# A change to a kernel

A Trainium2 kernel in raw Bass. Each change is traced through the code before it is run; then its result is given, and at the end why.

## The inputs

From the reference program:

~~~python
D_MODEL = 1024
BATCH = 1
SEQ = 128
DEPTH = 1
DEC_BATCH = 1
DEC_SEQ = 1024
PAST_LEN = 128
GRID_W = 64
ML_HEADS = 4
ML_DK = 128
ML_DV = 128
ML_WIDTH = ML_HEADS * ML_DV
HG_HEADS = 4
HG_DK = 128
HG_DV = 128
HG_WIDTH = HG_HEADS * HG_DV
AT_HEADS = 8
AT_KV_HEADS = 2
AT_GROUP = AT_HEADS // AT_KV_HEADS
AT_HD = 64
AT_WIDTH = AT_HEADS * AT_HD
N_BRANCH = 3
BRANCH_W = ML_WIDTH
FFN_HIDDEN = -(-8 * D_MODEL // (3 * 256)) * 256
CHUNK = 64
Q_BLOCK = 128
ROPE_THETA = 10000.0
EPS = 1e-6
IN_SIZES = (ML_HEADS * ML_DK, ML_HEADS * ML_DK, ML_WIDTH, ML_WIDTH, 2 * 2 * ML_HEADS,
            HG_HEADS * HG_DK, 2 * HG_HEADS * HG_DK, HG_WIDTH, HG_WIDTH,
            AT_HEADS * AT_HD, AT_KV_HEADS * AT_HD, AT_KV_HEADS * AT_HD, N_BRANCH * D_MODEL)
IN_COLS = 2 * ML_HEADS * ML_DK + 2 * ML_WIDTH + 4 * ML_HEADS + 3 * HG_HEADS * HG_DK + 2 * HG_WIDTH + (AT_HEADS + 2 * AT_KV_HEADS) * AT_HD + N_BRANCH * D_MODEL
~~~

The reference program's inputs, by name, type and shape:

~~~text
x_prompt: float32 [1, 128, 1024]
x_sample: float32 [1, 1024, 1024]
c: float32 [1, 1024]
cache_k: float32 [1, 1, 128, 2, 64]
cache_v: float32 [1, 1, 128, 2, 64]
state_ml_C: float32 [1, 1, 2, 4, 128, 128]
state_ml_n: float32 [1, 1, 2, 4, 128]
state_ml_m: float32 [1, 1, 2, 4]
state_hg_S: float32 [1, 1, 2, 4, 128, 128]
c_ctx: float32 [1024]
w_ada: float32 [1, 1024, 6144]
b_ada: float32 [1, 6144]
norm1_g: float32 [1, 1024]
norm2_g: float32 [1, 1024]
w_in: float32 [1, 1024, 8464]
ml_gate_b: float32 [1, 2, 2, 4]
ml_norm_g: float32 [1, 512]
hg_lb_logits: float32 [1, 2, 512]
hg_norm_g: float32 [1, 512]
q_norm_g: float32 [1, 64]
k_norm_g: float32 [1, 64]
w_branch: float32 [1, 3, 512, 1024]
w_out: float32 [1, 1024, 1024]
w_ffn_in: float32 [1, 1024, 5632]
w_ffn_out: float32 [1, 2816, 1024]
final_g: float32 [1024]
~~~

## The kernel

This version passes the check below. Parts that the changes do not touch are left out, as marked.

~~~python
from contextlib import ExitStack
import concourse.bass as bass
import numpy as np
from concourse import mybir
F32 = mybir.dt.float32
F32R = mybir.dt.float32r
I32 = mybir.dt.int32
BF16 = mybir.dt.bfloat16
ALU = mybir.AluOpType
ACT = mybir.ActivationFunctionType
AX = mybir.AxisListType
P = 128
D = 1024
KD = D // P
CTX, LAT = 128, 1024
T = CTX + LAT
NT = T // P
TH = T // 3
HT = T // 2
AW = HT + 64
# ... lines 21 to 28 left out
NP = NH // 2
# ... lines 30 to 44 left out
def three_passes(pe, out, lhs, rhs, first, last, onto=False):
    for n, (a, b) in enumerate(HL):
        mm = pe.matmul(out, lhs[a], rhs[b], start=first and n == 0, stop=last and n == 2, skip_group_check=onto)
    return mm
# ... lines 49 to 59 left out
    def sb(self, name, shape, dt=F32):
        return self.stack.enter_context(self.nc.sbuf_tensor(f"{self.tag}_{name}", shape, dt))
# ... lines 62 to 69 left out
        self.eng, self.sem, self.n = eng, sem, 0
# ... lines 71 to 92 left out
def columns(v, link, g, cols, n, done, lo=0, hi=KD):
    b0 = 24 * n
    cols = cols.rearrange("p (t v) -> p t v", v=2)
    shift, scale = slice(lo, hi), slice(KD + lo, KD + hi)
# ... lines 97 to 101 left out
def front(nc, g):
    io, ps = g.io, g.ps
# ... lines 104 to 108 left out
    with Phase(nc, "prj") as ph:
# ... lines 110 to 122 left out
        junk = stage[:, 1024:2048]
        mg = ph.sb("mg", [P, NT, 2, GR])
        rows = ph.sb("rows", [80, P])
        sig = ph.sb("sig", [P, 16])
        ss, ms, rstd, half = (ph.sb(n, [P, NT]) for n in ("ss", "ms", "rstd", "half"))
# ... lines 128 to 133 left out
        KH = KD // 2
# ... lines 135 to 266 left out
        def _(pe):
            def turn(n):
                gi_, k = n // KD, n % KD
                t0, nt = GROUPS[gi_]
                if k == 0:
                    pe.wait_ge(xs_done, t0 + nt)
                if gi_ == 2:
                    bank = 4 + n % 2
                    if k < 2:
                        pe.wait_ge(row_done, 3 + k)
                    else:
                        pe.wait_ge(h_full, nth(2, k - 2))
                else:
                    bank = n % 4
                    if n >= 4:
                        pe.wait_ge(turn_ev, n - 3)
                for i in range(nt):
                    mm = pe.transpose(ps[:, bank, i * P:(i + 1) * P], xt[:, t0 + i, k * P:(k + 1) * P], g.ident[:])
                mm.then_inc(turned, 1)
# ... lines 286 to 300 left out
            def tile(b, i):
# ... lines 302 to 304 left out
                bank = n % 6
# ... lines 306 to 418 left out
        def _(act):
# ... lines 420 to 447 left out
            def put_tok(b, i):
                n = NT * b + i
                slot = n % 6
                bank = BANK0[i] if b == 0 else (n - NT) % 6
# ... lines 452 to 529 left out
        def _(v):
# ... lines 531 to 538 left out
            def scale(n):
# ... lines 540 to 655 left out
class Fill:
    def __init__(self, nc, hs, g, rows):
        sb = lambda name, shape, dt=F32: hs.enter_context(nc.sbuf_tensor(f"fill_{name}", shape, dt))
# ... lines 659 to 674 left out
        self.hi, self.lo, self.mm, self.ev = (sem(n) for n in ("hi", "lo", "mm", "ev"))
        self.g, self.rows, self.count = g, rows, len(rows)
        self.tiles = self.count + 2
        self.at = {"PE": 0, "ACT": 0, "DVE": 0, "SP": 0}
        self.pending = None
    def _next(self, who, n, most):
        lo = self.at[who]
        self.at[who] = min(lo + n, most)
        return range(lo, self.at[who])
    def bank(self, u):
# ... lines 685 to 701 left out
    def half(self, pe, b):
# ... lines 703 to 747 left out
def mlstm(nc, g):
    io, ps = g.io, g.ps
    V1 = DK + 1
    SC, TR, CA, CB, YT, CT = range(6)
    OUT = (4, 0, 4)
    with Phase(nc, "mls") as ph:
# ... lines 754 to 764 left out
        cols = ph.sb("cols", [P, NT, 4])
# ... lines 766 to 768 left out
        sq = ph.sb("sq", [P, 3, P])
        ss, ms, rstd, half = (ph.sb(n, [P, NT]) for n in ("ss", "ms", "rstd", "half"))
# ... lines 771 to 838 left out
                gp.wait_ge(sem["ms"], h + 1)
                gp.tensor_tensor(rstd[:], ms[:], half[:], ALU.pow).then_inc(sem["rstd"], 1)
            gp.wait_ge(sem["cout"], 32 * HEADS)
        @block.tensor
        def _(pe):
# ... lines 844 to 868 left out
            def out(h, n):
# ... lines 870 to 872 left out
                for d in range(2):
                    for j in range(3):
                        t = 3 * n + j
                        c = slice(t * P, t * P + P)
                        to = ps[:, OUT[n] + d, j * V1:j * V1 + V1]
# ... lines 878 to 904 left out
                pe.wait_ge(sem["cols"], 3 * h + 2)
# ... lines 906 to 924 left out
        def _(act):
# ... lines 926 to 929 left out
                act.activation(acol[:], c6[:, :, 0:2], ACT.Copy).then_inc(sem["cols"], 1)
                act.activation(cols[:], c6[:, :, 2:6], ACT.Exp).then_inc(sem["cols"], 1)
# ... lines 932 to 934 left out
                act.activation(decb[s][:], decb[s][:], ACT.Exp).then_inc(sem["cols"], 1)
                act.wait_ge(sem["cols"], 3 * h + 1)
# ... lines 937 to 946 left out
            def work(h):
# ... lines 948 to 959 left out
                    act.activation(sq[:], y[:, 3 * n:3 * n + 3, :], ACT.Square).then_inc(sem["sq"], 1)
# ... lines 961 to 963 left out
                act.activation(ms[:], ss[:], ACT.Copy, bias=EPS, scale=1.0 / DK).then_inc(sem["ms"], 1)
# ... lines 965 to 972 left out
                act.activation(yt[:].rearrange("p (a n) -> p a n", a=3), ps[:, CA:CA + 3, 0:TH], ACT.Copy,
                               scale=gn[s][:, 0:1]).then_inc(sem["yte"], 1)
# ... lines 975 to 998 left out
                        v.wait_ge(sem["cols"], 3 * h + 3)
# ... lines 1000 to 1051 left out
                    v.wait_ge(sem["sq"], 3 * h + n + 1)
                    if h and n == 0:
                        v.wait_ge(sem["ms"], h)
                    v.tensor_reduce(ss[:, three], sq[:], AX.X, ALU.add).then_inc(sem["ss"], 1)
                fill.split(v, 2)
                v.wait_ge(sem["rstd"], h + 1)
# ... lines 1058 to 1065 left out
def hgrn(nc, g):
    io, ps = g.io, g.ps
    LEVELS = 8
    OUT = (4, 5, 6)
    with Phase(nc, "hgr") as ph:
# ... lines 1071 to 1082 left out
        sq = tot[1][:, 0, 0:TH].rearrange("p (j c) -> p j c", j=3)
        ss, ms, rstd, half = (ph.sb(n, [P, NT]) for n in ("ss", "ms", "rstd", "half"))
# ... lines 1085 to 1091 left out
        def taken(l, d):
# ... lines 1093 to 1129 left out
        def _(gp):
            gp.memset(half[:], -0.5).then_inc(sem["const"], 1)
            gp.memset(ad[:], 0.0).then_inc(sem["const"], 1)
            for h in range(HEADS):
# ... lines 1134 to 1140 left out
                for n in range(3):
                    three = slice(3 * n, 3 * n + 3)
                    gp.wait_ge(sem["ms"], 3 * h + n + 1)
                    gp.tensor_tensor(rstd[:, three], ms[:, three], half[:, three], ALU.pow).then_inc(sem["rstd"], 1)
            gp.wait_ge(sem["cout"], 32 * HEADS)
        @block.tensor
        def _(pe):
            def level(h, l, dirs=(0, 1)):
                s = h % 2
                for d in dirs:
                    bank = 2 * (l % 2) + d
                    if l == 1:
                        pe.wait_ge(sem["ini"], 2 * h + d + 1)
                    if l >= 2:
                        pe.wait_ge(sem["upd"], 14 * h + 2 * (l - 2) + d + 1)
                        pe.wait_ge(sem["pc"], 12 * h + taken(l - 2, d))
# ... lines 1157 to 1171 left out
            def work(h):
# ... lines 1173 to 1191 left out
                for d in range(2):
# ... lines 1193 to 1198 left out
                    for t in range(NT):
                        bank, col = 2 + 2 * d + t // 5, t % 5 * 64
# ... lines 1201 to 1205 left out
                def turn(m):
                    n, d = m // 2, m % 2
                    first = 3 * n if d == 0 else 6 - 3 * n
                    if m < 2:
                        pe.wait_ge(sem["upd"], 14 * h + 12 + d + 1)
                        pe.wait_ge(sem["far"], 4 * h + 2)
                    else:
                        pe.wait_ge(sem["kte"], 6 * h + m - 1)
                    for j in range(3):
                        c = slice((first + j) * P, (first + j) * P + P)
                        mm = pe.transpose(ps[:, m % 2, j * P:j * P + P], kp[:, d, c], g.ident[:])
                    mm.then_inc(sem["ktm"], 1)
# ... lines 1218 to 1263 left out
        def _(act):
            def retain(h):
# ... lines 1266 to 1268 left out
                act.activation(kp[:], hf[:], ACT.Sigmoid, scale=-1.0).then_inc(sem["gates"], 1)
                act.activation(tot[0][:], hf[:], ACT.Sigmoid).then_inc(sem["gates"], 1)
            def work(h):
                s = h % 2
                fill.store(act, 5)
                for d in range(2):
                    act.wait_ge(sem["lmm"], 16 * h + 12 + d + 1)
                    kb, qb = far_order(d)
                    for half_ in range(2):
                        at, to = 64 * half_ + 32 * kb, 64 * half_ + 32 * qb
# ... lines 1279 to 1282 left out
                for d in range(2):
                    act.wait_ge(sem["lmm"], 16 * h + 14 + d + 1)
                    kb, qb = far_order(d)
                    rows, to = slice(64 * kb, 64 * kb + 64), slice(64 * qb, 64 * qb + 64)
# ... lines 1287 to 1303 left out
                for n in range(3):
                    act.wait_ge(sem["omm"], 3 * h + n + 1)
                    act.activation(sq.rearrange("p j c -> p (j c)"), ps[:, OUT[n], 0:TH], ACT.Square).then_inc(sem["sq"], 1)
                    act.wait_ge(sem["ss"], 3 * h + n + 1)
                    act.activation(ms[:, 3 * n:3 * n + 3], ss[:, 3 * n:3 * n + 3], ACT.Copy, bias=EPS, scale=1.0 / DK
                                   ).then_inc(sem["ms"], 1)
# ... lines 1310 to 1327 left out
        def _(v):
# ... lines 1329 to 1337 left out
            def work(h):
# ... lines 1339 to 1395 left out
                for n in range(3):
                    three = slice(3 * n, 3 * n + 3)
                    v.wait_ge(sem["sq"], 3 * h + n + 1)
                    if h:
                        v.wait_ge(sem["ms"], 3 * h - 2 + n)
                    v.tensor_reduce(ss[:, three], sq, AX.X, ALU.add).then_inc(sem["ss"], 1)
# ... lines 1402 to 1405 left out
                for n in range(3):
                    three = slice(3 * n, 3 * n + 3)
                    v.wait_ge(sem["rstd"], 3 * h + n + 1)
# ... lines 1409 to 1422 left out
def attention(nc, g):
    io, ps = g.io, g.ps
# ... lines 1425 to 1430 left out
    with Phase(nc, "att") as ph:
# ... lines 1432 to 1468 left out
        use = lambda i, k: 2 + 5 * i + k
        branch_unit = lambda u: (4 * (u // 12) + u % 4, u % 12 // 4)
        @block.sync
        def _(sp):
# ... lines 1473 to 1479 left out
            with nc.allow_non_contiguous_dma(reason="rows of 64 values"):
# ... lines 1481 to 1488 left out
                for kv in range(KV):
                    src = g.tok_dram[:, C_AV + kv * HD:C_AV + kv * HD + HD]
                    sp.dma_start(va[:, 0:8, kv, 0:HD], src[CTX:T, :].rearrange("(t p) v -> p t v", p=P)).then_inc(sem["kv"], 16)
                    sp.dma_start(va[:, 9, kv, 0:HD], src[0:CTX, :]).then_inc(sem["kv"], 16)
# ... lines 1493 to 1496 left out
            sp.dma_start(g.outs["k"], kn[:, 0].rearrange("p h d -> p (h d)")).then_inc(sem["kout"], 16)
            sp.dma_start(g.outs["v"], g.tok_dram[0:CTX, C_AV:C_AV + KV * HD]).then_inc(sem["kout"], 16)
# ... lines 1499 to 1509 left out
        def _(gp):
# ... lines 1511 to 1514 left out
            gp.tensor_tensor(krs[:], kms[:], khalf[:], ALU.pow).then_inc(sem["kpow"], 1)
            gp.wait_ge(sem["qd"], 3)
            gp.tensor_tensor(qrs[:], qms[:], khalf[:, 0:AH], ALU.pow).then_inc(sem["qpow"], 1)
            def rope(n):
                gp.wait_ge(sem["qd"], 4 * n + 4 + 3)
                gp.tensor_tensor(qrs[:], qms[:], khalf[:, 0:AH], ALU.pow).then_inc(sem["qpow"], 1)
# ... lines 1521 to 1543 left out
        def _(pe):
# ... lines 1545 to 1569 left out
            for part in range(2):
                rows = (P, H1)[part]
# ... lines 1572 to 1640 left out
            def group(i, kv, more):
# ... lines 1642 to 1644 left out
                if more:
                    if kv == 0:
                        pe.wait_ge(sem["part"], 2 * i + 2)
                    else:
                        pe.wait_ge(sem["part"], 2 * i + 3)
# ... lines 1650 to 1667 left out
            pe.wait_ge(sem["part"], 1)
# ... lines 1669 to 1684 left out
        def _(act):
# ... lines 1686 to 1711 left out
            for n in range(12):
                act.wait_ge(sem["ktm"], n + 1)
                part, kv, (t0, nt) = n // 6, n // 3 % 2, ((0, 4), (4, 4), (8, 2))[n % 3]
                rows = (P, H1)[part]
                act.activation(kt[part][0:rows, kv, t0 * P:(t0 + nt) * P], ps[0:rows, n % 6, 0:nt * P], ACT.Copy).then_inc(sem["kte"], 1)
# ... lines 1717 to 1722 left out
            for c in range(AH):
                act.activation(prc[:, c * P:c * P + P], ps[:, 4 + c // G, c % G * P:c % G * P + P], ACT.Exp,
                               bias=mxc[:, c:c + 1], scale=QS).then_inc(sem["cex"], 1)
# ... lines 1726 to 1743 left out
            def group(i, kv, more):
# ... lines 1745 to 1747 left out
                for j in range(NT):
                    act.wait_ge(sem["s2"], 9 * n + j + 1)
                    act.wait_ge(sem["pv"], 9 * n + j + 1)
                    act.activation(pt[j % 3][:], ps[:, ST + j % 3, :], ACT.Exp, scale=QS).then_inc(sem["ex"], 1)
# ... lines 1752 to 1783 left out
        def _(v):
# ... lines 1785 to 1860 left out
            split(0, sem["part"])
            split(1, sem["part"])
# ... lines 1863 to 1894 left out
            def tile(i, more, more2):
                for kv in range(KV):
                    if more:
# ... lines 1898 to 1902 left out
                        split(kv, sem["part"])
# ... lines 1904 to 1921 left out
def branch_tile(pe, ps, t, ws, y, banks=None, thirds=range(3)):
# ... lines 1923 to 1931 left out
def tail(nc, g):
    io, ps = g.io, g.ps
    KB, NB = 4, 3
    KH = KD // 2
    BL = 512
    with Phase(nc, "tail") as ph:
        wide = g.zb[:, 0:8 * T].rearrange("p (k t) -> p k t", t=T)
        wide_f = g.zf[:, 0:8 * T].rearrange("p (k t) -> p k t", t=T)
        ys = [None, g.ys0[:], wide]
        spare, spare_f = g.ys0[:].rearrange("p k t -> p (k t)"), g.yf[:].rearrange("p t d -> p (t d)")
# ... lines 1942 to 1944 left out
        wo = [[spare[:, 2 * D * k + D * n:2 * D * k + D * n + D] for n in range(2)] for k in range(4)]
        wo += [[g.wt[:, 2 * n + (k - 4) // 2, k % 2 * D:k % 2 * D + D] for n in range(2)] for k in range(4, KD)]
        bg = [g.xf[:, i, :] for i in range(4)]
        part = [g.xf[:, 4 + i, :] for i in range(2)]
# ... lines 1949 to 1954 stand in the diff
        halves = lambda x, ks, a: x.rearrange("p k (v a n) -> p k v a n", a=2, n=64)[:, ks, :, a, :]
        LOW, HIGH = slice(0, KH), slice(KH, KD)
# ... lines 1957 to 1964 left out
        blocks = [spare[:, KH * HT * n:KH * HT * n + KH * HT] for n in range(4)]
# ... lines 1966 to 1969 left out
        slot = {n: freer[:, 5 * D + D * i:6 * D + D * i] for i, n in enumerate(EARLY)}
        slot_f = {n: free[:, 5 * D + D * i:6 * D + D * i] for i, n in enumerate(EARLY)}
# ... lines 1972 to 1995 left out
        t2_w = [x_flat[:, BL * p:BL * p + BL] for p in range(NP)]
        o_w = [[freer[:, 5 * D:6 * D], freer[:, 6 * D:7 * D]], [g.zb[:, 9 * D:10 * D], g.zb[:, 10 * D:11 * D]],
               [flat_wt[:, 0:D], flat_wt[:, D:2 * D]]]
        a_w = [[freer[:, 7 * D:7 * D + AW], freer[:, 7 * D + AW:7 * D + 2 * AW]],
               [freer[:, 8 * D + 256:8 * D + 256 + AW], flat_wt[:, WT0 + D:WT0 + D + AW]],
               [flat_wt[:, 2 * D:2 * D + AW], flat_wt[:, 2 * D + AW:2 * D + 2 * AW]]]
        p1 = [flat_wtf[:, 3328 + BL * r:3328 + BL * r + BL] for r in range(2)] + [g.hole[:, BL * r:BL * r + BL] for r in range(2)]
        p7 = [x_flat[:, BL * r:BL * r + BL] for r in range(4)]
        y = [free[:, D * r:D * r + D] for r in range(4)] + [x_flat[:, 2 * D + D * r:3 * D + D * r] for r in range(4)]
        y += [free[:, 4 * D:5 * D]]
        g2, g2p, fg = (x_flat[:, D * n:D * n + D] for n in (6, 7, 8))
        tmp, junk = flat_wtf[:, 7552:7552 + BL], free[:, 5 * D + BL:6 * D]
        CX = 8
# ... lines 2009 to 2014 stand in the diff
                return t2_w[p]
            return (wrow[p], wrow[NP + p], None, wrow[p][:, BL:D], wrow[p][:, 0:BL], wrow[NP + p][:, 0:BL],
                    wrow[NP + p][:, BL:D])[n]
# ... lines 2018 to 2020 left out
            return sum(32 if i < 2 * NP else 16 for i in range(u % 4, u + 1, 4))
        def sums_of(u):
# ... lines 2023 to 2029 stand in the diff
        done_in = [ph.sem(f"done_in{i}") for i in range(2)]
        bg_in = [ph.sem(f"bg_in{i}") for i in range(4)]
# ... lines 2032 to 2035 left out
        mm_done, taken, bg_sig, summed, m_hi, m_lo = (ph.sem(n) for n in ("mm_done", "taken", "bg_sig", "summed", "m_hi", "m_lo"))
# ... lines 2037 to 2049 left out
        p1_mm, p1_kept, ctx_mm, last_mm = (ph.sem(n) for n in ("p1_mm", "p1_kept", "ctx_mm", "last_mm"))
        took, scaled_y, added, c_in = (ph.sem(n) for n in ("took", "scaled_y", "added", "c_in"))
        ctx_in, low_in, high_in = (ph.sem(n) for n in ("ctx_in", "low_in", "high_in"))
        y_sq, y_mean, y_rstd, y_done = (ph.sem(n) for n in ("y_sq", "y_mean", "y_rstd", "y_done"))
        y_out = ph.sem("y_out")
        APART = (6, 7, 2)
# ... lines 2056 to 2066 stand in the diff
            def stored(i):
                if i >= 2:
                    sp.wait_ge(taken, place[0, i - 2] + 1)
# ... lines 2070 to 2111 left out
            sp.wait_ge(m_lo, KD)
# ... lines 2113 to 2141 left out
            def operand(u):
                n, p = divmod(u, NP)
                at, k = PRODUCTS[n][0], k_in[u % 4]
# ... lines 2145 to 2148 left out
                        sp.wait_ge(a_out[n], 32 * NP)
                    r = (NP * (3, 5)[n] + p) * P
                    sp.dma_start(raw_operand(u)[:, 0, :], g.a_dram[r:r + P, 0:64]).then_inc(k, 16)
# ... lines 2152 to 2172 stand in the diff
                sp.wait_ge(a_out[e], 32 * NP - 32)
            weight_row(0)
            operand(0)
# ... lines 2176 to 2188 left out
            for u in range(4, NU):
# ... lines 2190 to 2194 left out
                if u == 7:
                    sp.dma_start(g2p, g.gate_rows[0, D:2 * D].partition_broadcast(P)).then_inc(c_in, 16)
                    sp.dma_start(g2, g.gate_rows[1, D:2 * D].partition_broadcast(P)).then_inc(c_in, 16)
                    sp.dma_start(fg, io["final_g"].partition_broadcast(P)).then_inc(c_in, 16)
                if u == 10:
# ... lines 2200 to 2203 left out
                    residual_in(CX, ctx_in)
# ... lines 2205 to 2208 left out
                if u in (37, 38, 39, 40):
                    residual_in(u - 33, high_in)
                if u == 42:
# ... lines 2212 to 2219 stand in the diff
            gp.memset(half[:], -0.5).then_inc(pool, 1)
            for n in range(8 * NB):
                if n >= 4:
                    gp.wait_ge(taken, n - 3)
                r = (8 * GATES[n][0] + GATES[n][1]) * P
                gp.dma_start(bg[n % 4], g.bg_dram[r:r + P, :]).then_inc(bg_in[n % 4], 16)
            for i in range(NT):
                gp.wait_ge(squared, i + 1)
                gp.tensor_scalar(ms[:, i:i + 1], ss[:, i:i + 1], 1.0 / D, EPS, ALU.mult, ALU.add).then_inc(pool, 1)
                gp.wait_ge(pool, i + 2)
                gp.tensor_tensor(rstd[:, i:i + 1], ms[:, i:i + 1], half[:], ALU.pow).then_inc(rstd_done, 1)
# ... lines 2231 to 2252 left out
            def inverse(i, early, late, n):
                gp.wait_ge(y_sq, late)
                gp.wait_ge(y_mean, early)
                gp.tensor_tensor(ms[:, i:i + 1], ms[:, i:i + 1], sq[:, n:n + 1], ALU.add).then_inc(pool, 1)
                gp.wait_ge(pool, NT + 1 + (1 if i == CX else i - 2 if i >= 4 else i + 6))
                gp.tensor_tensor(rstd[:, i:i + 1], ms[:, i:i + 1], half[:], ALU.pow).then_inc(y_rstd, 1)
            for p in range(NP):
                gp.wait_ge(k_lo, 2 * p + 1)
                low, up = wrow[p][:, 0:BL], wrow[p][:, BL:D]
                gp.tensor_tensor(low, up, low, ALU.subtract).then_inc(t_done, 1)
            for p in range(NP):
# ... lines 2264 to 2267 left out
                low, up, other = wrow[p][:, 0:BL], wrow[p][:, BL:D], wrow[r][:, BL:D]
                gp.tensor_tensor(t2_w[p], other, low, ALU.subtract).then_inc(t_done, 1)
                gp.tensor_tensor(up, other, up, ALU.subtract).then_inc(t_done, 1)
            inverse(CX, 1, 2, 2 * CX + 1)
            for p in range(NP):
                low = wrow[NP + p][:, 0:BL]
                gp.wait_ge(k_lo, 2 * (NP + p) + 1)
                gp.wait_ge(t_done, NP + 2 * p + 1)
# ... lines 2276 to 2283 stand in the diff
                act.wait_ge(y_in[k], 16)
                act.activation(ys[n][:, k, :], ys[n][:, KB + k, :].bitcast(F32), ACT.Copy).then_inc(y_hi, 1)
            def weight_hi(n, s):
                act.wait_ge(w_in[s], 16)
                act.wait_ge(mm_done, 4 + 4 * s)
                act.activation(w[0][s], raw[s], ACT.Copy).then_inc(w_hi, 1)
            def out_hi(k):
                act.wait_ge(wo_in[k % 4], 16 * (k // 4) + 16)
                act.wait_ge(mm_done, 8 if k < 4 else 12 if k < 6 else 16)
# ... lines 2293 to 2298 stand in the diff
                act.wait_ge(bg_in[m % 4], 16 * (m // 4) + 16)
                act.activation(bg[m % 4], bg[m % 4], ACT.Sigmoid).then_inc(bg_sig, 1)
            for n in (1, 2):
                for t in range(8):
                    if t < 4 if n == 1 else t >= 4:
                        gate(place[0, t])
                    gate(place[n, t])
# ... lines 2306 to 2310 left out
                    else:
                        if t < 4:
# ... lines 2313 to 2319 stand in the diff
            out_hi(7)
            for k in range(3, KD):
                merged_hi(k)
            def square(i):
# ... lines 2324 to 2326 left out
                act.activation(xs[i % 2], x1[i % 2], ACT.Square, accum_out=ss[:, i:i + 1]).then_inc(squared, 1)
            def normed(i):
                act.wait_ge(rstd_done, i + 1)
                act.activation(xs[i % 2], x1[i % 2], ACT.Copy, scale=rstd[:, i:i + 1]).then_inc(xs_done, 1)
            def modulated(i):
# ... lines 2332 to 2336 left out
                for k in range(KD):
                    to = hm[i % 2][:, k, :] if k < KH else wide_f[:, k, i * P:i * P + P]
# ... lines 2339 to 2414 left out
            for n in range(6):
                act.wait_ge(mm, first_index(n, 1))
# ... lines 2417 to 2437 left out
            def operand_hi(u):
# ... lines 2439 to 2446 left out
                act.activation(o_w[e][0][:, 0:wide_w], raw_weight(u), ACT.Copy).then_inc(k_hi, 1)
                act.wait_ge(k_in[u % 4], loads_of(u))
                act.activation(in_units(a_w[e][0])[:, lo:, :], raw_operand(u)[:, lo:, :], ACT.Copy).then_inc(k_hi, 1)
# ... lines 2450 to 2452 left out
            def square_y(i, h, at, n, early=0):
                act.wait_ge(added, at)
                if n > 1:
                    act.wait_ge(y_sq, n - 1)
                act.activation(junk, y[i][:, BL * h:BL * h + BL], ACT.Square, scale=1.0 / 32.0,
                               accum_out=sq[:, 2 * i + h:2 * i + h + 1]).then_inc(y_sq, 1)
                if early:
                    act.wait_ge(y_sq, n)
                    act.activation(ms[:, i:i + 1], sq[:, 2 * i + h:2 * i + h + 1], ACT.Copy, bias=EPS).then_inc(y_mean, 1)
# ... lines 2462 to 2472 left out
            for u in range(2, NU):
# ... lines 2474 to 2479 left out
                if u == 26:
                    square_y(CX, 0, 1, 1, 1)
                if u == 27:
                    square_y(CX, 1, 2, 2)
                if 28 <= u < 32:
                    square_y(u - 28, 0, u - 28 + 3, u - 28 + 3, 1)
                if u in (60, 62, 64, 66):
                    r = (u - 60) // 2
# ... lines 2488 to 2495 stand in the diff
            def branch_lo(n, k):
                x = ys[n]
# ... lines 2498 to 2501 left out
                v.tensor_tensor(w[1][s], raw[s], w[0][s].bitcast(F32), ALU.subtract).then_inc(w_lo, 1)
            def out_lo(k):
# ... lines 2504 to 2510 stand in the diff
            for n in (1, 2):
                for t in range(8):
                    if n == 2 and t == 0:
                        weight_lo(2, 1)
                    m = place[n, t]
                    into = g.merged[:, t, :]
                    if t < 4 if n == 1 else t >= 4:
                        at = place[0, t]
                        v.wait_ge(done_in[t % 2], 16 * (t // 2) + 16)
                        v.wait_ge(bg_sig, at + 1)
                        if n == 1:
                            v.tensor_tensor(into, done[t % 2], bg[at % 4], ALU.mult).then_inc(taken, 1)
                        else:
                            link(v.tensor_tensor(done[t % 2], done[t % 2], bg[at % 4], ALU.mult))
                            v.tensor_tensor(into, into, done[t % 2], ALU.add).then_inc(taken, 1)
                    v.wait_ge(mm_done, 8 * (n - 1) + t + 1)
                    v.wait_ge(bg_sig, m + 1)
                    to, by = (x.rearrange("p (a n) -> p a n", a=3) for x in (into if n == 1 and t >= 4 else part[t % 2], bg[m % 4]))
                    if n == 1 and t == 2:
                        v.tensor_tensor(to[:, 0:2], ps[:, APART[0]:APART[0] + 2, 0:TH], by[:, 0:2], ALU.mult)
# ... lines 2531 to 2543 stand in the diff
                        if t == 6:
                            weight_lo(n + 1, 0)
                    else:
                        if t < 4:
# ... lines 2548 to 2554 stand in the diff
            for k in range(3, KD):
                merged_lo(k)
            v.wait_ge(g_in, 32)
            v.wait_ge(m_lo, KD)
# ... lines 2559 to 2604 left out
            def second_sum(j, q, at):
                v.wait_ge(mm, at)
                v.wait_ge(u1_done, 2 * j + q + 1)
                v.tensor_tensor(u2[q], u1[q], ps[:, BANK[3][q], 0:width(q)], ALU.add).then_inc(u2_done, 1)
            def up_second(j, q, at):
                v.wait_ge(mm, at)
                v.wait_ge(u2_done, 2 * j + q + 1)
                v.tensor_tensor(u2[q], u2[q], ps[:, BANK[4][q], 0:width(q)], ALU.add).then_inc(v_done, 1)
# ... lines 2613 to 2627 left out
            def weights_first():
                r = raw[0]
                v.wait_ge(f_in[0], 16)
                v.tensor_tensor(slot_f[4][:, BL:2 * BL], block_of(r, A21), block_of(r, A22), ALU.add).then_inc(f_sum, 1)
                v.wait_ge(f_sum, 1)
                v.tensor_tensor(slot_f[1][:, BL:2 * BL], slot_f[4][:, BL:2 * BL], block_of(r, A11), ALU.subtract).then_inc(f_sum, 1)
                v.tensor_tensor(slot_f[3][:, BL:2 * BL], block_of(r, A11), block_of(r, A21), ALU.subtract).then_inc(f_sum, 1)
# ... lines 2635 to 2660 left out
            first_sum(0, 0, first_index(1, 0))
            second_sum(0, 0, first_index(3, 0))
            ffn_lo(6, s4_first, 7)
            up_second(0, 0, first_index(4, 0))
# ... lines 2665 to 2669 left out
            up_first(0, 0, first_index(5, 0), 0)
            later_lo("t2", 1)
            later_lo("b21", 1)
            gate_second(0, 0, first_index(6, 0), 0)
# ... lines 2674 to 2687 stand in the diff
            ffn_lo(4, source(4, 1), 12)
            gate_second(0, 1, first_index(6, 1), 0)
            ffn_lo(5, source(5, 1), 13)
            def operand_lo(u):
                n = u // NP
                e, wide_w, lo = u % 3, D if n < 2 else BL, 0 if n < 2 else 2
                v.wait_ge(k_hi, 2 * u + 1)
                v.tensor_tensor(o_w[e][1][:, 0:wide_w], raw_weight(u), o_w[e][0][:, 0:wide_w].bitcast(F32), ALU.subtract).then_inc(k_lo, 1)
# ... lines 2696 to 2698 left out
                v.tensor_tensor(in_units(a_w[e][1])[:, lo:, :], raw_operand(u)[:, lo:, :], in_units(a_w[e][0])[:, lo:, :].bitcast(F32),
                                ALU.subtract).then_inc(k_lo, 1)
            def gate_in(i, h, src, by, at, n, bank=True):
                v.tensor_tensor(tmp, src, by[:, BL * h:BL * h + BL], ALU.mult).then_inc(took if bank else scaled_y, 1)
                v.wait_ge(took if bank else scaled_y, at)
                part = y[i][:, BL * h:BL * h + BL]
                v.tensor_tensor(part, part, tmp, ALU.add).then_inc(added, 1)
                v.wait_ge(added, n)
            def norm(i, at):
                v.wait_ge(y_rstd, at)
                v.scalar_tensor_tensor(out=y[i], in0=y[i], scalar=rstd[:, i:i + 1], in1=fg,
                                       op0=ALU.mult, op1=ALU.mult).then_inc(y_done, 1)
# ... lines 2711 to 2748 left out
            for u in range(2, NU):
# ... lines 2750 to 2763 left out
                if u in (35, 36):
                    v.wait_ge(k_mm, 3 * NP)
                    v.wait_ge(p1_kept, 4)
                    for r in (2 * u - 70, 2 * u - 69):
                        v.tensor_tensor(p1[r], p1[r], ps[:, Y[r], :], ALU.add).then_inc(took, 1)
                if 37 <= u < 41:
                    r = u - 37
                    v.wait_ge(took, 10)
                    gate_in(r, 1, p1[r], g2, r + 1, 7 + r, False)
                if u in (46, 47):
                    v.wait_ge(k_mm, 4 * NP)
                    v.wait_ge(t_done, 4 * NP)
                    for r in (2 * u - 92, 2 * u - 91):
                        v.tensor_tensor(p7[r], p1[r], ps[:, X[r], :], ALU.add).then_inc(took, 1)
                if 48 <= u < 52:
                    r = u - 48
                    v.wait_ge(high_in, 128)
                    gate_in(4 + r, 0, p1[r], g2, 5 + r, 11 + r, False)
                if u in (57, 59, 61, 63):
                    r = (u - 57) // 2
                    v.wait_ge(k_mm, 5 * NP)
                    v.wait_ge(took, 14)
                    v.tensor_tensor(p7[r], p7[r], ps[:, Y[r], :], ALU.add).then_inc(took, 1)
                    v.wait_ge(took, 15 + r)
                    gate_in(4 + r, 1, p7[r], g2, 9 + r, 15 + r, False)
                if 68 <= u < 72:
                    r = u - 68
                    v.wait_ge(k_mm, 6 * NP)
                    gate_in(4 + r, 0, ps[:, X[r], :], g2, 19 + r, 19 + r)
                if u >= 73:
                    norm(u - 69, u - 71)
# ... lines 2795 to 2806 stand in the diff
        def _(pe):
            for m in range(16):
# ... lines 2809 to 2813 left out
                if m == 0:
                    pe.sem_inc(mm_done, 1)
                    continue
                if m == 2:
                    branch_tile(pe, ps, t, [x[s] for x in w], ys[n], APART, range(2))
                    pe.wait_ge(taken, place[1, 0] + 1)
                    branch_tile(pe, ps, t, [x[s] for x in w], ys[n], APART, range(2, 3)).then_inc(mm_done, 1)
                    continue
                if m > 2:
                    pe.wait_ge(taken, place[1 + (m - 2) // 8, (m - 2) % 8] + 1)
                branch_tile(pe, ps, t, [x[s] for x in w], ys[n]).then_inc(mm_done, 1)
            def turn(i):
                pe.wait_ge(xs_done, i + 1)
                if i >= 2:
                    pe.wait_ge(scaled, i - 1)
                for k in range(KD):
                    ins = pe.transpose(ps[:, 4 + 2 * (i % 2) + k // 4, k % 4 * P:k % 4 * P + P], xs[i % 2][:, k * P:k * P + P],
                                       g.ident[:])
# ... lines 2832 to 2838 stand in the diff
                if i == NT - 1 and k in (3, 5):
                    ins.then_inc(wo_used, 1)
            pe.wait_ge(taken, place[2, 6] + 1)
            for k in range(KD):
                pe.wait_ge(m_lo, k + 1)
                pe.wait_ge(wo_lo, k + 1)
                out(0, k)
                if k == 0:
                    pe.wait_ge(taken, 8 * NB)
                out(1, k)
            for i in range(2, NT):
# ... lines 2850 to 2859 stand in the diff
                ws = [x.rearrange("p (k n) -> p k n", k=KH) for x in weight_hi_lo[n]]
                for k in range(KH):
                    ins = three_passes(pe, ps[:, BANK[n][q], 0:width(q)], [x[:, k, :] for x in ws],
# ... lines 2863 to 2867 left out
            for q in range(2):
                for n in range(7):
# ... lines 2870 to 2880 left out
                    if q == 0 and n == 3:
                        turn(NT - 1)
# ... lines 2883 to 2890 left out
                        product(n, q)
            with pe.Fori(0, 10) as i:
# ... lines 2893 to 2902 stand in the diff
                    ins = rows(u, -1, u == 0, u == 2 * NP - 1, False, 6 + c, BL * c)
                return ins
            FREE_X = {1: (p1_kept, 1), 2: None, 3: (took, 3), 4: (took, 7), 5: (took, 11), 6: (took, 15)}
            def unit(u):
                n, p = divmod(u, NP)
                onto = PRODUCTS[n][2]
# ... lines 2909 to 2916 left out
                for r in range(4):
                    if p == 0 and FREE_X.get(n):
                        sem, at = FREE_X[n]
                        pe.wait_ge(sem, at + r)
                    if u == 2 * NP and r >= 2:
                        pe.wait_ge(took, r - 1)
                    ins = rows(u, r, p == 0 and not onto, p == NP - 1, onto)
# ... lines 2924 to 2928 left out
                        pe.wait_ge(c_done, 2 * NH - 1)
                    ins = context(u)
# ... lines 2931 to 2941 stand in the diff
def build(nc, io, outs):
    with ExitStack() as stack:
        g = Core()
        g.io, g.outs = io, outs
# ... lines 2946 to 2956 left out
        sb = lambda n, s, d=F32: stack.enter_context(nc.sbuf_tensor(n, s, d))
        g.ps = stack.enter_context(nc.psum_tensor("ps", [P, 8, 512], F32))
# ... lines 2959 to 2985 left out
        with nc.sbuf_tensor("merged", [P, KD, T], F32) as g.merged:
# ... lines 2987 to 2993 left out
        g.zb = sb("zb", [P, 9 * T + D], F32R)
# ... lines 2995 to 2999 left out
def lay_out(i):
    w_in = np.asarray(i["w_in"])[0]
    o = {}
    at = {}
# ... lines 3004 to 3006 left out
        at[name] = w_in[:, pos:pos + n]
# ... lines 3008 to 3011 left out
    last = np.concatenate([at["ak"], at["av"], at["mg"]], axis=1)
# ... lines 3013 to 3063 left out
def kernel(**inputs):
# ... lines 3065 to 3070 left out
    outs = {name: nc.dram_tensor(f"out_{name}", shape, F32, kind="ExternalOutput").ap() for name, shape in OUTS}
    build(nc, io, outs)
    r = run_bass_kernel_spmd(nc, [arrays], core_ids=[0]).results[0]
    y_prompt, y_sample, k, v, ml_s, ml_m, hg_s = (np.asarray(r[f"out_{name}"]) for name, _ in OUTS)
# ... lines 3075 to 3079 left out
~~~

## The check

Each version is built for the chip and then run in the instruction-level simulator with its race detector on. The run must end, and the outputs must be finite and agree with the reference within bounds. A version can fail by a data race, a semaphore race, a deadlock, NaN or inf, wrong values, a read of memory that it has not written, or a refusal by the build. The simulator fills memory that was never written with NaN and refuses most reads of bytes that still belong to an earlier tile.

## Change 1, to the kernel above

~~~diff
--- before.py
+++ after.py
@@ -1949,6 +1949,8 @@
         done = [g.xf[:, 6 + i, :] for i in range(2)]
         g1 = g.zf[:, 8 * T:8 * T + 2 * D].rearrange("p (a n) -> p a n", a=2)
         h = [wide, g.xb]
+        first_hi = [spare[:, 8 * D:9 * D], g.zb[:, 8 * T + 2 * D:9 * T + D]]
+        first_tile = lambda i: first_hi[0][:, i * P:i * P + P] if i < NT - 1 else first_hi[1]
         free, freer = g.merged[:].rearrange("p k t -> p (k t)"), g.mergedr
         x1, xs = ([free[:, (2 * n + i) * D:(2 * n + i + 1) * D] for i in range(2)] for n in range(2))
         hm = [x.rearrange("p (k n) -> p k n", k=KD) for x in (free[:, 4 * D:5 * D], g.hole[:])]
@@ -2009,6 +2011,7 @@
         X, Y = (0, 1, 2, 3), (4, 5, 6, 7)
         PRODUCTS = ((0, X, False), (2, X, True), (1, Y, False), (3, X, False), (4, Y, False), (5, X, True), (6, Y, True))
         NU = 7 * NP
+        ENDS = (slice(0, BL // 2), slice(BL // 2, BL))
         def raw_weight(u):
             n, p = divmod(u, NP)
             if n == 2:
@@ -2023,7 +2026,7 @@
             n, p = divmod(u, NP)
             return {2: NP + 2 * p + 1, 3: NP + 2 * p + 2, 4: p + 1, 5: 3 * NP + p + 1}.get(n, 0)
         ss, ms, rstd = (ph.sb(n, [P, NT]) for n in ("ss", "ms", "rstd"))
-        sq = ph.sb("sq", [P, 2 * NT])
+        sq = ph.sb("sq", [P, 2 * NT + 1])
         half = ph.sb("half", [P, 1])
         y_in = [ph.sem(f"y_in{k}") for k in range(KB)]
         w_in = [ph.sem(f"w_in{i}") for i in range(2)]
@@ -2056,11 +2059,20 @@
         GATES = [(n, t) for t in range(4) for n in range(2)] + [(1, t) for t in range(4, 8)]
         GATES += [(2, t) for t in range(4)] + [(n, t) for t in range(4, 8) for n in (0, 2)]
         place = {x: i for i, x in enumerate(GATES)}
-        def turn_in(i):
-            return {2: 0}.get(i, i - 1)
+        TURNS = {(2, 5): 0, (3, 1): 1, (3, 6): 2} | {(i, 5): i - 1 for i in range(4, NT)}
         def first_index(n, q):
             return 7 * q + n + 1
         FIRST_LO = {0: 1, 1: 2, 2: 5, 3: 3, 4: 4, 5: 6, 6: 7}
+        def rows_of(i):
+            if i == CX:
+                return 0, 64
+            v = 1 + 2 * (i % 4)
+            return v * P + 64 * (i // 4), (v + 1) * P + 64 * (i // 4)
+        def put_rows(eng, i, at, n):
+            r, to = rows_of(i)[n], 64 * (1 - n if i == CX else n)
+            eng.wait_ge(y_done, at)
+            dst = g.outs["y_prompt"][r:r + 64, :] if i == CX else g.outs["y_sample"][r - CTX:r - CTX + 64, :]
+            eng.dma_start(dst, y[i][to:to + 64, :]).then_inc(y_out, 16)
         block = ph.block()
         @block.sync
         def _(sp):
@@ -2152,21 +2164,13 @@
                 lo = 1 if n < 2 else 2
                 r = (NP * at + p) * P
                 sp.dma_start(raw_operand(u)[:, lo:, :], in_units(g.a_dram[r:r + P, 64 * lo - 64:HT])).then_inc(k, 16)
-            def rows_of(i):
-                if i == CX:
-                    return 0, 64
-                v = 1 + 2 * (i % 4)
-                return v * P + 64 * (i // 4), (v + 1) * P + 64 * (i // 4)
             def residual_in(i, sem):
                 for n, r in enumerate(rows_of(i)):
                     at = 64 * (1 - n if i == CX else n)
                     sp.dma_start(y[i][at:at + 64, :], g.x1_dram[r:r + 64, :]).then_inc(sem, 16)
             def put_y(i, at):
-                sp.wait_ge(y_done, at)
-                for n, r in enumerate(rows_of(i)):
-                    to = 64 * (1 - n if i == CX else n)
-                    dst = g.outs["y_prompt"][r:r + 64, :] if i == CX else g.outs["y_sample"][r - CTX:r - CTX + 64, :]
-                    sp.dma_start(dst, y[i][to:to + 64, :]).then_inc(y_out, 16)
+                for n in range(2):
+                    put_rows(sp, i, at, n)
             sp.wait_ge(f_lo, 7 * L + 6)
             sp.wait_ge(mm, 14 * L + 2)
             for e in range(2):
@@ -2212,8 +2216,9 @@
                     put_y(CX, 1)
             for i in (4, 5, 6, 7):
                 put_y(i, i - 2)
-            for i in range(4):
+            for i in range(3):
                 put_y(i, i + 6)
+            put_rows(sp, 3, 9, 0)
             sp.wait_ge(y_out, 32 * NT)
         @block.gpsimd
         def _(gp):
@@ -2276,8 +2281,15 @@
                 gp.tensor_tensor(low, low, t2_w[p], ALU.subtract).then_inc(t_done, 1)
             for r in range(4):
                 inverse(4 + r, 6 + r, 11 + r, 2 * (4 + r))
-            for r in range(4):
+            for r in range(3):
                 inverse(r, 2 + r, 15 + r, 2 * r + 1)
+            gp.wait_ge(y_sq, 18)
+            gp.tensor_tensor(ms[:, 3:4], ms[:, 3:4], sq[:, 7:8], ALU.add).then_inc(pool, 1)
+            gp.wait_ge(y_sq, 19)
+            gp.wait_ge(pool, NT + 10)
+            gp.tensor_tensor(ms[:, 3:4], ms[:, 3:4], sq[:, 2 * NT:2 * NT + 1], ALU.add).then_inc(pool, 1)
+            gp.wait_ge(pool, NT + 11)
+            gp.tensor_tensor(rstd[:, 3:4], ms[:, 3:4], half[:], ALU.pow).then_inc(y_rstd, 1)
         @block.scalar
         def _(act):
             def branch_hi(n, k):
@@ -2293,6 +2305,11 @@
                 act.activation(wo[k][0], quarter[k % 4], ACT.Copy).then_inc(wo_hi, 1)
             def merged_hi(k):
                 act.wait_ge(summed, k + 1)
+                if k == 0:
+                    act.wait_ge(mm_done, 8)
+                    act.activation(first_hi[1], g.merged[:, 0, D:T], ACT.Copy).then_inc(m_hi, 1)
+                    act.activation(first_hi[0], g.merged[:, 0, 0:D], ACT.Copy).then_inc(m_hi, 1)
+                    return
                 act.wait_ge(mm_done, 16)
                 act.activation(h[0][:, k, :], g.merged[:, k, :], ACT.Copy).then_inc(m_hi, 1)
             def gate(m):
@@ -2313,7 +2330,8 @@
                             out_hi(t)
                         if t in (5, 6):
                             out_hi(t - 1)
-            merged_hi(0)
+                        if t == 6:
+                            merged_hi(0)
             merged_hi(1)
             out_hi(6)
             merged_hi(2)
@@ -2488,8 +2506,16 @@
                     square_y(4 + r, 1, 15 + r, 7 + r, 1)
                 if 70 <= u < 74:
                     square_y(u - 66, 0, u - 70 + 19, u - 70 + 11)
-            for r in range(4):
+            for r in range(3):
                 square_y(r, 1, 23 + r, 15 + r)
+            for c in range(2):
+                act.wait_ge(added, 26 + c)
+                act.wait_ge(y_sq, 17 + c)
+                n = (7, 2 * NT)[c]
+                act.activation(junk[:, ENDS[c]], y[3][:, BL:D][:, ENDS[c]], ACT.Square, scale=1.0 / 32.0,
+                               accum_out=sq[:, n:n + 1]).then_inc(y_sq, 1)
+            put_rows(act, 3, 9, 1)
+            act.wait_ge(y_out, 32 * NT)
         @block.vector
         def _(v):
             link = Chain(v, dve)
@@ -2504,7 +2530,12 @@
                 v.wait_ge(wo_hi, k + 1)
                 v.tensor_tensor(wo[k][1], quarter[k % 4], wo[k][0].bitcast(F32), ALU.subtract).then_inc(wo_lo, 1)
             def merged_lo(k):
-                v.wait_ge(m_hi, k + 1)
+                v.wait_ge(m_hi, k + 2)
+                if k == 0:
+                    v.wait_ge(taken, place[0, 6] + 1)
+                    v.tensor_tensor(h[1][:, 0, D:T], g.merged[:, 0, D:T], first_hi[1].bitcast(F32), ALU.subtract)
+                    v.tensor_tensor(h[1][:, 0, 0:D], g.merged[:, 0, 0:D], first_hi[0].bitcast(F32), ALU.subtract).then_inc(m_lo, 1)
+                    return
                 if k == 4:
                     v.wait_ge(summed, KD)
                 v.tensor_tensor(h[1][:, k, :], g.merged[:, k, :], h[0][:, k, :].bitcast(F32), ALU.subtract).then_inc(m_lo, 1)
@@ -2531,13 +2562,15 @@
                         v.tensor_tensor(to[:, 2], ps[:, APART[2], 0:TH], by[:, 2], ALU.mult).then_inc(taken, 1)
                     else:
                         v.tensor_tensor(to, ps[:, 3 * (t % 2):3 * (t % 2) + 3, 0:TH], by, ALU.mult).then_inc(taken, 1)
+                    v.wait_ge(taken, m + 1)
                     if n == 2 and t == 7:
-                        merged_lo(0)
-                    v.wait_ge(taken, m + 1)
+                        merged_lo(1)
                     if n == 1 and t < 4:
                         link(v.tensor_tensor(into, into, part[t % 2], ALU.add))
                     if n == 2:
                         v.tensor_tensor(into, into, part[t % 2], ALU.add).then_inc(summed, 1)
+                    if n == 2 and t == 6:
+                        merged_lo(0)
                     if n < 2:
                         if 2 <= t < 6:
                             branch_lo(n + 1, t - 2)
@@ -2548,7 +2581,6 @@
                             out_lo(t)
                         if t in (5, 6):
                             out_lo(t - 1)
-            merged_lo(1)
             out_lo(6)
             merged_lo(2)
             out_lo(7)
@@ -2674,14 +2706,14 @@
             later_lo("t3", 1)
             first_sum(0, 1, first_index(1, 1))
             later_lo("t1", 1)
+            second_sum(0, 1, first_index(3, 1))
             later_lo("t4", 1)
-            second_sum(0, 1, first_index(3, 1))
             later_lo("b22", 1)
+            up_second(0, 1, first_index(4, 1))
             v.wait_ge(f_in[1], 16)
             weight_sums(1, 3)
             ffn_lo(0, source(0, 1), 8)
             ffn_lo(1, source(1, 1), 9)
-            up_second(0, 1, first_index(4, 1))
             ffn_lo(2, source(2, 1), 10)
             ffn_lo(3, source(3, 1), 11)
             up_first(0, 1, first_index(5, 1), 0)
@@ -2795,12 +2827,19 @@
             def last(r):
                 v.wait_ge(last_mm, r + 1)
                 gate_in(r, 1, ps[:, Y[r], :], g2, 23 + r, 23 + r)
+            def last_part(c):
+                part = y[3][:, BL:D][:, ENDS[c]]
+                v.wait_ge(last_mm, 4 + c)
+                v.tensor_tensor(tmp[:, ENDS[c]], ps[:, Y[3], ENDS[c]], g2[:, BL:D][:, ENDS[c]], ALU.mult).then_inc(took, 1)
+                v.wait_ge(took, 26 + c)
+                v.tensor_tensor(part, part, tmp[:, ENDS[c]], ALU.add).then_inc(added, 1)
             last(0)
             last(1)
             norm(0, 6)
             last(2)
+            last_part(0)
+            last_part(1)
             norm(1, 7)
-            last(3)
             norm(2, 8)
             norm(3, 9)
         @block.tensor
@@ -2832,7 +2871,8 @@
                 ins.then_inc(turned, 1)
             def out(i, k):
                 for n in range(2):
-                    ins = three_passes(pe, ps[:, 2 * (i % 2) + n, :], [x[:, k, i * P:i * P + P] for x in h],
+                    ins = three_passes(pe, ps[:, 2 * (i % 2) + n, :], [x[:, k, i * P:i * P + P] for x in h] if k else
+                                       [first_tile(i), h[1][:, 0, i * P:i * P + P]],
                                        [x[:, 512 * n:512 * n + 512] for x in wo[k]], k == 0, k == KD - 1)
                 if k == KD - 1:
                     ins.then_inc(o_mm, 1)
@@ -2850,10 +2890,8 @@
                 pe.wait_ge(gated, i - 1)
                 for k in range(KD):
                     out(i, k)
-                    if k == 5:
-                        turn(turn_in(i))
-                if i == 2:
-                    turn(1)
+                    if (i, k) in TURNS:
+                        turn(TURNS[i, k])
             def product(n, q):
                 v0, v1 = Q[q]
                 name = ORDER[n]
@@ -2893,10 +2931,10 @@
                 for s in range(2):
                     step(2 * i + 1 + s)
             step(L)
-            def rows(u, r, start=False, stop=False, onto=False, bank=None, cols=0):
+            def rows(u, r, start=False, stop=False, onto=False, bank=None, cols=0, part=slice(0, BL)):
                 e, lo = u % 3, 128 + 128 * r
-                return three_passes(pe, ps[:, PRODUCTS[u // NP][1][r] if bank is None else bank, :],
-                                    [x[:, lo:lo + P] for x in a_w[e]], [x[:, cols:cols + BL] for x in o_w[e]],
+                return three_passes(pe, ps[:, PRODUCTS[u // NP][1][r] if bank is None else bank, part],
+                                    [x[:, lo:lo + P] for x in a_w[e]], [x[:, cols:cols + BL][:, part] for x in o_w[e]],
                                     start, stop, onto)
             def context(u):
                 for c in range(2):
@@ -2931,11 +2969,15 @@
                 ins.then_inc(k_mm, 1)
             for u in range(NU - 3):
                 unit(u)
-            for r in range(4):
+            for r in range(3):
                 for u in range(NU - 3, NU):
                     if r == 0:
                         pe.wait_ge(k_lo, 2 * u + 2)
                     ins = rows(u, r, False, u == NU - 1, True)
+                ins.then_inc(last_mm, 1)
+            for part in ENDS:
+                for u in range(NU - 3, NU):
+                    ins = rows(u, 3, False, u == NU - 1, True, part=part)
                 ins.then_inc(last_mm, 1)
 OUTS = [("y_prompt", [CTX, D]), ("y_sample", [LAT, D]), ("k", [CTX, KV * HD]), ("v", [CTX, KV * HD]),
         ("ml_s", [2, HEADS * P, DK + 1]), ("ml_m", [HEADS, 2]), ("hg_s", [2, HEADS * P, DK])]
~~~

### Trace

1. The hunks in order.
- Names: `first_hi` is `spare[:, 8D:9D]` plus `g.zb[:, 8T+2D:9T+D]`. `ENDS` is columns 0:256 and 256:512. `sq` grows from 18 to 19 columns. `TURNS` replaces `turn_in`. `rows_of` moves up, and the new `put_rows` takes the body of `put_y`.
- SP stores tile 3's first half only, and ACT stores the second half, both on `y_out`.
- GpSimd splits `inverse(3)` into two adds and one pow (`y_sq`, `pool`, `y_rstd`).
- ACT runs `merged_hi(0)` at n=2, t=6 with two `m_hi` increments. The last square is split in two.
- DVE runs `merged_lo(0)` at t=6 and `merged_lo(1)` at t=7. `second_sum(0, 1)` and `up_second(0, 1)` move earlier. `last(3)` becomes `last_part(0)` and `last_part(1)`.
- PE: `out` takes another operand for k=0, turns move, `rows` gains `part`, and the final bank is produced in two column halves (`last_mm` reaches 5).

2. Does `first_hi` fit and is it free? T=1152 and D=1024. `zb` has 9T+D=11392 columns, and the tail is 11264:11392, 128 wide, matching `g.merged[:, 0, D:T]`. `g1` ends at 8T+2D=11264, so the two are disjoint. `wo` uses spare 0:8192, while `first_hi[0]` takes 8192:9216. Branch 1 reads `g.ys0` as `ys[1]`, and `act.wait_ge(mm_done, 8)` covers m=0..7, all of n=1. `blocks[3]` spans 6912:9216 and would reuse these bytes. The lines that fill it are left out. `wo[3]` in the same block is needed until tile 8, and `first_hi[0]` only until tile 7. No fault is printed.

3. Do the `m_hi` and `m_lo` counts agree? `merged_hi(0)` gives 2 and the others 1 each, so k needs k+2, as written. `m_lo` stays at 8, so `wait_ge(m_lo, KD)` holds.

4. Does the earlier `merged_lo(0)` overwrite live gate rows, if `g.xb` shares bytes with `g.xf`? h[1][:, 0] would be columns 0:1152, on bg[0]. Counting GATES gives (0,6)=20, (2,6)=21, (0,7)=22, (2,7)=23. Slots 0 and 1 are last used by 20 and 21. At n=2, t=6 DVE has passed `v.wait_ge(taken, m + 1)` with m+1=22. Row 1, columns 1152:2304, lies on slot 1. At t=7 it now follows taken >= 24. Both close, and no later bg DMA exists since n stops at 23.

5. Can those moves deadlock? ACT reaches `merged_hi(0)` after the t=6 gates, needing summed >= 1 and mm_done >= 8, both from t=0 or earlier. DVE at t=7 waits m_hi >= 3, from `merged_hi(1)` after ACT's t=7 gates, with mm_done 16. PE's m=15 needs `place[2, 5] + 1`=20, already reached. No cycle. `into` for t=7 is added afterwards and `merged_lo(1)` does not read it.

6. Turns: tile 0 at (2,5), 1 at (3,1), 2 at (3,6), 3 at (4,5), 7 at (8,5), and 8 in the product loop. out(3) begins after gated >= 2, which comes from tiles 0 and 1, neither needing turn(1). turn(2) needs xs_done 3 and scaled 1, from tiles already issued. Output banks 4..7 differ from out's 0..3. Closed.

7. The moved sums: `second_sum(0, 1)` waits mm >= 11 and `up_second(0, 1)` waits mm >= 12. The `ORDER` table is left out. The printed lows before `second_sum` include t3 and t1, and `up_second` has all of them. The order of `u1_done`, `u2_done` and `v_done` increments is preserved. No cycle is shown.

8. The statistics of tile 3. `y_sq` stands at 17 after r=2, then 18 and 19. `pool` is 1+9+1+4+3=18 before tile 3, so the adds give 19=NT+10 and 20=NT+11, matching both waits. The dropped `y_mean` wait of 5 is covered by the earlier wait for 9 in `inverse(7, ...)` on the same queue. Column 18 exists in `sq`. `y_rstd` reaches 9 for `norm(3, 9)`.

9. `took` is 25 after r=2, then 26 and 27, and `added` likewise. The `tmp` halves are disjoint, and r=2's use ended at `wait_ge(added, 25)`. Stores: 8 tiles of 32 plus 16 plus 16 is 288=32*NT, so both final waits require every increment. Closed.

10. The last bank. PE's new loop: `for part in ENDS:` then `rows(u, 3, False, u == NU - 1, True, part=part)` and `ins.then_inc(last_mm, 1)`. `PRODUCTS[6][1]` is Y=(4,5,6,7), so r=3 means bank 7. Part 0 writes columns 0:256 with nine matmuls, and last_mm becomes 4. PE then issues nine more into bank 7, columns 256:512, with no wait between the halves.

11. Meanwhile DVE runs `v.wait_ge(last_mm, 4 + c)` with c=0 and then multiplies `ps[:, Y[3], ENDS[0]]`, a read of bank 7, all 128 partitions. Is that read ordered against PE's second half? Its only PE wait is last_mm >= 4, met before the second half completes. Between the halves PE waits for neither `took` nor `added`. The columns are disjoint, but the Trainium skill's PSUM page states that a TensorE write and a VectorE read in one bank and 32-partition quadrant collide even at disjoint columns, and that separation must be by bank and quadrant.

12. Does timing hide it? The nine second-half matmuls stream 9*256 columns, about 1 µs at the warm clock, directly after the increment that releases the DVE. The DVE may still be in `last(2)`, but its waits impose no order. The former `last(3)` waited for the whole bank to finish. The early `m == 2` case splits by bank (6, 7, then 2), so it has no such overlap.

13. Forecast: the copied operands, counts and moved waits hold in the printed lines. The split of bank 7 leaves TensorE writing it while VectorE reads it, with no ordering either way. The expected first failure is this PSUM bank conflict. The remaining doubt is whether the two accesses are reported when their columns differ.

Verdict before the run: it fails with a data race (chance of passing: 27 in 100).

### Result

The version failed with a data race.

~~~text
PsumBankConflict: PSUM bank conflict (core 0): DVE READ(ps) and the earlier PE WRITE(ps) both use PSUM bank 7, partitions 0-31, and nothing orders them: the earlier instruction is PE instruction #14700 and engine DVE is only synchronized with PE instructions through #14691.
Prior Instruction I-19306 :  PE Matmult out=[dt.float32@ps_set+3840:[[4096, 128], [1, 256]]] in=[dt.float32r@zb_set+9472:[[11392, 128], [1, 256]], dt.float32r@wt_set+6144:[[8192, 128], [1, 128]]] start_tensor_calc=False stop_tensor_calc=True tile_size=(128, 128) tile_position=(0, 0)  update:S[tail_last_mm]++1
Current Instruction I-16185 : DVE TensorTensor wait:S[tail_last_mm]>=4 out=[dt.float32@wtf_set+7552:[[8192, 128], [1, 256]]] in=[dt.float32@ps_set+3584:[[4096, 128], [1, 256]], dt.float32@xf_set+6656:[[9216, 128], [1, 256]]] op=AluOpType.mult  update:S[tail_took]++1
~~~

## Trying a fix

Steps 10 and 11 found this. PE #14700 (I-19306) writes columns 256:512 of bank 7, while I-16185 waits only for `tail_last_mm` 4, reached at PE #14691. Making PE wait for `took` 26 before the second half orders that read first and keeps both halves.

~~~diff
--- before.py
+++ after.py
@@ -2976,5 +2976,7 @@
                     ins = rows(u, r, False, u == NU - 1, True)
                 ins.then_inc(last_mm, 1)
-            for part in ENDS:
+            for c, part in enumerate(ENDS):
+                if c:
+                    pe.wait_ge(took, 26)
                 for u in range(NU - 3, NU):
                     ins = rows(u, 3, False, u == NU - 1, True, part=part)
~~~

`took` reaches 26 only when the multiply of `last_part(0)` has read bank 7, so the second half cannot meet that read. The multiply needs only `last_mm` 4, already signalled, so no cycle arises; `took` 27 follows `last_mm` 5 and hence the new wait. The second read waits for all of bank 7. The remaining risk is a fault in the statistics or the final stores that stopping here concealed. Chance of passing: 88 in 100.

The patched version passed the check.

The run bears out the cause: with PE held for `took` 26 before the second half, the conflict on bank 7 is gone and no second fault shows. The patched version was not run on a chip. The patch cures the fault and keeps both halves. It gives up the overlap of the second half's matmuls with the first multiply; the first add and square may still run beside them.

## Why change 1 failed

TensorE and VectorE must be kept apart per bank and quadrant, not per address; the message and the Trainium skill's PSUM page both rest on this. Before the change the full-width `rows` and `v.wait_ge(last_mm, r + 1)` admitted the read only after the whole bank was written.

A chip would be harmed when the accesses overlap: the page reports `PSUM_COLLISION`, status 1004 and wrong data for readers. Overlap is possible, since nothing holds PE back from the second half while VectorE reads the first; the failing version was not run on a chip.

The trace in hindsight. The forecast was right. Step 11 decided it, built on step 10's bank 7 and nine matmuls per half, a count that the message's two PE numbers match. The doubt in step 13, whether disjoint columns are reported, is settled: they are. Step 2 (the fill of `blocks`), step 6 (who increments `gated`) and step 7 (`ORDER`) rested on left-out lines. The patched version keeps `first_hi`, `TURNS` and the moved sums and passes, so the simulator finds no fault there, which settles nothing about the chip. Step 12's 1 µs is an estimate, not run.

To carry over. When a matmul output is split into column halves so that VectorE can start on the first, check whether both halves lie in one PSUM bank and quadrant. If they do, the read needs an order against the second half's matmuls as well, since disjoint columns do not separate the engines.
